# A change to a kernel

A Trainium2 kernel in raw Bass. Each change is traced through the code before it is run; then its result is given, and at the end why.

## The inputs

From the reference program:

~~~python
D_MODEL = 1024
BATCH = 1
SEQ = 256
DEPTH = 1
DEC_BATCH = 1
DEC_SEQ = 1024
PAST_LEN = 128
D_MIX = D_MODEL
POOL_WIDTH = D_MIX // 2
POOL_WINDOWS = (2, 4, 8, 16)
POOL_GROUP = POOL_WIDTH // len(POOL_WINDOWS)
MLSTM_WIDTH = D_MIX - POOL_WIDTH
MLSTM_HEADS = 4
MLSTM_HEAD_DIM = MLSTM_WIDTH // MLSTM_HEADS
CHUNK = 128
N_GATE_COLS = 4 * MLSTM_HEADS
OFF_POOL = 0
OFF_Q = OFF_POOL + POOL_WIDTH
OFF_K = OFF_Q + MLSTM_WIDTH
OFF_V = OFF_K + MLSTM_WIDTH
OFF_O = OFF_V + MLSTM_WIDTH
OFF_G = OFF_O + MLSTM_WIDTH
P_IN = OFF_G + N_GATE_COLS
N_GROUPS = 4
EXPERTS_PER_GROUP = 8
N_EXPERTS = N_GROUPS * EXPERTS_PER_GROUP
TOP_K_INNER = 2
D_EXPERT = D_MODEL // 2
MOE_BLOCK = 128
EPS = 1e-6
kernel_name = "hymba_pool_mlstm_hmoe_encoder"
_drawn_inputs = setup_inputs
def setup_inputs(seed: int = 0) -> dict:
    key = jax.random.key(seed)
    ks = jax.random.split(key, 20)
    f32 = jnp.float32
    nrm = lambda k, shape, s: jax.random.normal(k, shape, f32) * s
    H = MLSTM_HEADS
    i_bias = nrm(ks[6], (DEPTH, 2 * H), 0.1)
    f_bias = jnp.tile(jnp.linspace(3.0, 6.0, H, dtype=f32), 2)[None, :] + nrm(ks[7], (DEPTH, 2 * H), 0.1)
    return {
        "x_prompt": nrm(ks[0], (BATCH, SEQ, D_MODEL), 1.0),
        "x_sample": nrm(ks[1], (DEC_BATCH, DEC_SEQ, D_MODEL), 1.0),
        "norm1_g": 1.0 + nrm(ks[2], (DEPTH, D_MODEL), 0.05),
        "w_in": nrm(ks[3], (DEPTH, D_MODEL, P_IN), D_MODEL ** -0.5),
        "pool_w": nrm(ks[4], (DEPTH, len(POOL_WINDOWS), POOL_GROUP, POOL_GROUP), POOL_GROUP ** -0.5),
        "pool_scale": 1.0 + nrm(ks[5], (DEPTH, POOL_WIDTH), 0.1),
        "gate_b": jnp.concatenate([i_bias, f_bias], axis=-1),
        "head_norm_g": 1.0 + nrm(ks[8], (DEPTH, MLSTM_WIDTH), 0.05),
        "w_out": nrm(ks[9], (DEPTH, D_MIX, D_MODEL), D_MIX ** -0.5),
        "norm2_g": 1.0 + nrm(ks[10], (DEPTH, D_MODEL), 0.05),
        "router_group_w": nrm(ks[11], (DEPTH, D_MODEL, N_GROUPS), D_MODEL ** -0.5),
        "router_group_b": nrm(ks[12], (DEPTH, N_GROUPS), 0.01),
        "router_expert_w": nrm(ks[13], (DEPTH, D_MODEL, N_GROUPS, EXPERTS_PER_GROUP), D_MODEL ** -0.5),
        "router_expert_b": nrm(ks[14], (DEPTH, N_GROUPS, EXPERTS_PER_GROUP), 0.01),
        "expert_w_gate": nrm(ks[15], (DEPTH, N_EXPERTS, D_MODEL, D_EXPERT), D_MODEL ** -0.5),
        "expert_w_up": nrm(ks[16], (DEPTH, N_EXPERTS, D_MODEL, D_EXPERT), D_MODEL ** -0.5),
        "expert_w_down": nrm(ks[17], (DEPTH, N_EXPERTS, D_EXPERT, D_MODEL), D_EXPERT ** -0.5),
        "final_norm_g": 1.0 + nrm(ks[18], (D_MODEL,), 0.05),
    }
def setup_inputs(seed=0):
    import zlib
    import numpy as np
    out = dict(_drawn_inputs(seed))
    spreads = {}
    factors = {'router_group_b': 3.399, 'router_expert_b': 3.554}
    for name, (base, spread) in spreads.items():
        noise = np.random.default_rng([zlib.crc32(name.encode()), seed]).standard_normal(out[name].shape)
        drawn = base * np.exp(spread * noise) if base else spread * noise
        out[name] = __import__('jax').numpy.asarray(drawn.astype(out[name].dtype))
    for name, factor in factors.items():
        out[name] = (out[name] * factor).astype(out[name].dtype)
    return out
~~~

## The kernel

This version passes the check below. Parts that the changes do not touch are left out, as marked.

~~~python
from contextlib import ExitStack
import numpy as np
import concourse.bass as bass
from concourse import mybir
F32 = mybir.dt.float32
F32R = mybir.dt.float32r
BF16 = mybir.dt.bfloat16
I32 = mybir.dt.int32
ALU = mybir.AluOpType
ACT = mybir.ActivationFunctionType
AX = mybir.AxisListType
P = 128
# ... lines 13 to 15 left out
def build(nc, x_prompt, x_sample, norm1_g, w_in, pool_w, pool_scale, gate_b, head_norm_g, w_out,
# ... lines 17 to 21 left out
    NT = T // P
    C0 = S0 // P
    KD = D // P
    NG = pool_w.shape[1]
    WINDOWS = (2, 4, 8, 16)
    H = head_norm_g.shape[1] // P
    PW, MW = NG * P, H * P
# ... lines 29 to 35 left out
    SEGS = [(0, 512), (512, 512), (1024, 256)]
    assert (NT, KD, NG, H, KF, E) == (10, 8, 4, 4, 4, 32) and D == 1024
# ... lines 38 to 40 left out
    pooled_dram = nc.dram_tensor("pooledT", (PW, T), F32).ap()
    ogate_dram = nc.dram_tensor("ogateT", (MW, T), F32).ap()
# ... lines 43 to 59 left out
    edge = const("edge", [P, NG, 16])
    wpool = const("wpool", [P, NG, P])
    pscale = const("pscale", [P, NG])
    hgain = const("hgain", [P, H])
# ... lines 64 to 75 left out
    hstat = const("hstat", [P, 2, NT, H])
# ... lines 77 to 98 left out
    qT = at("qT", Q0, [P, H, T], F32)
    kT = at("kT", Q0 + 20 * KB, [P, H, T], F32)
    v = at("v", Q0 + 40 * KB, [P, NT, H, P + 1], F32)
    PADW = 8 + S0 + 8 + S1 + 8
    pos = [8, 16 + S0]
    u_ext = at("u_ext", Q0, [P, NG, PADW], F32)
    ps_a = at("ps_a", Q0 + 4 * NG * PADW, [P, PADW], F32)
    ps_b = at("ps_b", Q0 + 4 * (NG + 1) * PADW, [P, PADW], F32)
    A0 = Q0 + 4 * (NG + 2) * PADW
# ... lines 108 to 113 left out
    V0 = Q0 + 40 * KB + 4 * NT * H * (P + 1)
# ... lines 115 to 117 left out
    h_fb = at("h_fb", X0, [P, 2, NT, MW], F32)
    wo_hi = at("wo_hi", X0 + 40 * KB, [P, KD, D], F32R)
    state = at("state", X0 + 72 * KB, [P, 2, H, P + 1], F32)
# ... lines 121 to 138 left out
    og = at("og", X0 + 76 * KB, [P, 2, H, P], F32)
# ... lines 140 to 167 left out
    psum = nc.alloc_psum_tensor("psum", [P, 8, 512], F32)
# ... lines 169 to 171 left out
    with ctx:
# ... lines 173 to 179 left out
        pool_step, consts_done, bias_zero, edges_done, gate_slot_zero = (
            sem(n) for n in ("pool_step", "consts_done", "bias_zero", "edges_done", "gate_slot_zero"))
        sq_done, root_done, xn_done, xt_ready, xhi_done, xlo_done = (
            sem(n) for n in ("sq_done", "root_done", "xn_done", "xt_ready", "xhi_done", "xlo_done"))
        pads_zero, whi_done, wlo_done, proj_ready, act_took, gates_took, v_took = (
            sem(n) for n in ("pads_zero", "whi_done", "wlo_done", "proj_ready", "act_took", "gates_took", "v_took"))
# ... lines 186 to 189 left out
        kq_ready, nm_ready, uk_done, wgt_done, s_done, qi_done, kv_ready, rdn_done, state_done, h_done = (
            sem(n) for n in ("kq_ready", "nm_ready", "uk_done", "wgt_done", "s_done", "qi_done", "kv_ready", "rdn_done", "state_done", "h_done"))
        wo_load = [sem(f"wo_load{i}") for i in range(2)]
        wohi_done, wolo_done = sem("wohi_done"), sem("wolo_done")
        c_in = [sem(f"c_in{i}") for i in range(2)]
        g2_in = sem("g2_in")
        xc_in = [sem(f"xc_in{i}") for i in range(2)]
        hsum_done, hss_done, hroot_done, hrecip_done, hn_done, hT_ready, mixf_done, mixhi_done, mixlo_done = (
            sem(n) for n in ("hsum_done", "hss_done", "hroot_done", "hrecip_done", "hn_done", "hT_ready", "mixf_done",
                             "mixhi_done", "mixlo_done"))
        out_ready, x1_done, x1root_done, xn2_done, xn2T_ready, xn2T_done, logits_ready, logits_taken = (
            sem(n) for n in ("out_ready", "x1_done", "x1root_done", "xn2_done", "xn2T_ready", "xn2T_done", "logits_ready",
                             "logits_taken"))
        xn2_out = [sem(f"xn2_out{i}") for i in range(2)]
        list_out = [sem(f"list_out{i}") for i in range(2)]
        chosen_done, rank_ready, slots_done, count_ready, rounds_done, wexp_done, wts_done = (
            sem(n) for n in ("chosen_done", "rank_ready", "slots_done", "count_ready", "rounds_done", "wexp_done",
                             "wts_done"))
        e_load = [sem(f"e_load{i}") for i in range(NST)]
        row_load = [sem(f"row_load{i}") for i in range(2)]
        gx_load = [sem(f"gx_load{i}") for i in range(2)]
        ehi_done, elo_done, piece_used, row_done, rows_copied, ext_ready, exhi_done, exlo_done = (
            sem(n) for n in ("ehi_done", "elo_done", "piece_used", "row_done", "rows_copied",
                             "ext_ready", "exhi_done", "exlo_done"))
        sg_done, h_ready, ht_ready, hthi_done, htlo_done, y_left, y_right, y_out, row_step = (
            sem(n) for n in ("sg_done", "h_ready", "ht_ready", "hthi_done", "htlo_done", "y_left", "y_right", "y_out",
                             "row_step"))
        f_in = [sem(f"f_in{i}") for i in range(NT)]
        f_out, gf_in, f_sum, f_root, f_done = sem("f_out"), sem("gf_in"), sem("f_sum"), sem("f_root"), sem("f_done")
# ... lines 219 to 238 stand in the diff
            if n < 4:
                return
            m = n - 4
            if m < NPROJ and proj[m][0] == "g":
                eng.wait_ge(gates_took, proj[m][2] + 1)
            elif m < NPROJ and proj[m][0] == "o":
                eng.wait_ge(ev_full, place["o", proj[m][1] - O, proj[m][2]] + 1)
            elif m < NPROJ:
                eng.wait_ge(act_took, act_results(m + 1))
            else:
                eng.wait_ge(v_took, m - NPROJ + 1)
        ring = []
        for n, (kind, m, s) in enumerate(proj):
            if kind == "o":
                ring.append(("o", m - O, s))
            for g in mixer_after.get(n, ()):
                ring += [("a", g, s2) for s2 in range(len(SEGS))]
        place = {key: i for i, key in enumerate(ring)}
        def chunk_of(step, back):
            if not back:
                return step
            return C0 - 1 - step if step < C0 else NT - 1 - (step - C0)
        NU = 4 * NT
        def unit(n):
            step, pair, d = n // 4, n // 2 % 2, n % 2
            return step, pair, d, chunk_of(step, d)
        def complete_after(t):
            return 4 * (C0 if t < C0 else max(t, NT - 1 + C0 - t) + 1)
# ... lines 267 to 287 left out
        def _(sp):
            def slice_in(m):
                if m >= 2:
                    sp.wait_ge(wlo_done, m - 1)
                if m == G:
                    sp.wait_ge(gate_slot_zero, 1)
                    for blk in range(4):
                        c = GATES + H * blk
                        sp.dma_start(w_st[:, m % 2, :, 32 * blk:32 * blk + H],
                                     w_in[0, :, c:c + H].rearrange("(p k) n -> p k n", k=KD)).then_inc(w_load[m % 2], 16)
                    return
                first = max(x for x in COL if x <= m)
                c = COL[first] + (m - first) * P
# ... lines 301 to 304 left out
            for dst, src in (
# ... lines 306 to 312 left out
            ):
                sp.dma_start(dst, src).then_inc(consts_in, 16)
            sp.wait_ge(bias_zero, 1)
            for d in range(2):
                for kind in range(2):
                    c = kind * 2 * H + d * H
                    sp.dma_start(gbias[32 * d:32 * d + H, kind:kind + 1],
                                 gate_b[0:1, c:c + H].rearrange("a h -> h a")).then_inc(consts_in, 16)
            for m in range(2, NSL):
                slice_in(m)
            for i in range(KD):
                if i < 2:
                    sp.wait_ge(wlo_done, NSL)
# ... lines 326 to 334 left out
            for i, t in enumerate(order):
                if i >= 2:
                    sp.wait_ge(mixlo_done, i - 1)
                sp.dma_start(mixf[:, i % 2, 0:NG, :], pooled_dram[:, t * P:(t + 1) * P]
# ... lines 339 to 342 left out
            def piece_in(piece, src, d2):
# ... lines 344 to 346 left out
                sp.dma_start(dst if d2 else dst.rearrange("p a n -> p (a n)"), src).then_inc(e_load[slot], 16)
# ... lines 348 to 385 left out
        def _(pool):
# ... lines 387 to 396 left out
            pool.memset(epsc[:, :], EPS).then_inc(consts_done, 1)
            pool.memset(onec[:, :], 1.0).then_inc(consts_done, 1)
            pool.wait_ge(pool_step, 1)
            pool.affine_select(out=ident[:, :], in_=ident[:, :], compare_op=ALU.not_equal, fill=1.0, base=0,
                               pattern=[[-1, P]], channel_multiplier=1).then_inc(consts_done, 1)
            for t in range(3, NT):
                x_in_tile(t)
            pool.memset(zero_row[:, :], 0.0).then_inc(consts_done, 1)
            pool.memset(onesb[:, :], 1.0).then_inc(consts_done, 1)
# ... lines 406 to 409 left out
            pool.affine_select(out=identb[:, :], in_=identb[:, :], compare_op=ALU.not_equal, fill=1.0, base=0,
                               pattern=[[-1, P]], channel_multiplier=1).then_inc(consts_done, 1)
            for d, sign in enumerate((1, -1)):
                pool.affine_select(out=maskb[:, d, :], in_=maskb[:, d, :], compare_op=ALU.is_ge, fill=MASKED, base=0,
                                   pattern=[[sign, P]], channel_multiplier=-sign).then_inc(consts_done, 1)
            pool.affine_select(out=laterb[:, :], in_=laterb[:, :], compare_op=ALU.is_ge, fill=0.0, base=-1,
                               pattern=[[1, P]], channel_multiplier=-1).then_inc(consts_done, 1)
# ... lines 417 to 421 left out
            pool.iota(rowval[:, :, :], pattern=[[T, 2], [P, NT]], base=0, channel_multiplier=1).then_inc(consts_done, 1)
# ... lines 423 to 427 left out
            pool.tensor_copy(ramp[:, :], ramp_i[:, 0:EPG]).then_inc(consts_done, 1)
            pool.tensor_copy(ebase[:, :], ramp_i[:, EPG:EPG + E]).then_inc(consts_done, 1)
            pool.dma_start(list_dram.rearrange("(q n) a -> q (n a)", q=80), sentinel[:, :]).then_inc(list_set, 16)
            for i, (kind, c, s) in enumerate(ring):
                a, n = SEGS[s]
                dram = ogate_dram if kind == "o" else pooled_dram
# ... lines 434 to 481 left out
            n_half = load_half_steps(pool)
            with pool.Fori(1, n_half) as j:
                list_in(2 * j + 1, 1)
                rows_in(2 * j + 1, 1)
                rows_out(2 * j - 2, 0)
                list_in(2 * j + 2, 0)
                rows_in(2 * j + 2, 0)
                rows_out(2 * j - 1, 1)
            rows_out(2 * n_half - 2, 0)
            rows_out(2 * n_half - 1, 1)
        @block.tensor
        def _(pe):
            def product3(out, a, b, start, stop):
                (a_hi, a_lo), (b_hi, b_lo) = a, b
                pe.matmul(out, a_hi, b_hi, start=start, stop=False)
                pe.matmul(out, a_hi, b_lo, start=False, stop=False)
                return pe.matmul(out, a_lo, b_hi, start=False, stop=stop)
            def picks(r):
                return row_picks[:, r:r + 1].broadcast_to([P, P])
            def one_row(row):
                return ident[0:64, row:row + 1].broadcast_to([64, P])
            def x_transposes(t):
                pe.wait_ge(xn_done, t + 1)
                if t >= 2:
                    pe.wait_ge(xlo_done, t - 1)
                for k in range(KD):
                    last = pe.transpose(psum[:, 4 + 2 * (t % 2) + k // 4, (k % 4) * P:(k % 4 + 1) * P],
                                        xn[:, t % 2, k:D:KD], ident[:, :])
                last.then_inc(xt_ready, 1)
# ... lines 511 to 516 stand in the diff
                    j = 3 * g + s - 4
                    if j >= 0:
                        pe.wait_ge(ev_full, place["a", j // 3, j % 3] + 1)
                    out = psum[:, 4 + (3 * g + s) % 4, :]
                    a, n = SEGS[s]
                    parts = [(0, 0, S0), (S0, 1, a + n - S0)] if s == 0 else [(0, 1, n)]
                    for col, seq, m in parts:
                        first = pos[seq] + a + col - (S0 if seq else 0)
                        last = pe.matmul(out[:, col:col + m], wpool[:, g, :], u_ext[:, g, first:first + m],
                                         start=True, stop=True)
                    last.then_inc(mixer_ready, 1)
            pe.wait_ge(consts_in, 16 * 11)
            for n, (kind, m, s) in enumerate(proj):
                a, length = SEGS[s]
                pe.wait_ge(wlo_done, m + 1)
                pe.wait_ge(xlo_done, (a + length) // P)
                bank_free(pe, n)
                for k in range(KD):
# ... lines 535 to 542 stand in the diff
                    pe.wait_ge(ev_full, place["a", NG - 1, 2] + 1)
                    pe.wait_ge(rows_ready, 1)
                    for c in range(NT):
                        for kind, row in enumerate((g_m, g_i, g_b)):
                            o = (c % 3) * 108 + kind * 36
                            last = pe.transpose(psum[:, 4 + c // 3, o:o + 36], row[0:36, c * P:(c + 1) * P],
                                                ident[0:36, 0:36])
                    last.then_inc(turned, 1)
                    for r in range(2 * H):
                        last = pe.matmul(psum[:, 7, 256 + r * NT:256 + (r + 1) * NT], one_row(32 * (r // H) + r % H), mlast[:, :],
                                         start=True, stop=True)
                    last.then_inc(dec_ready, 1)
            for t in range(NT):
                n = NPROJ + t
                if t == 0:
                    pe.wait_ge(wlo_done, NSL)
                bank_free(pe, n)
                for k in range(KD):
                    tok = slice(t * P, (t + 1) * P)
                    last = product3(psum[:, n % 4, :], (xT_hi[:, k, tok], xT_lo[:, k, tok]),
                                    (w_hi[:, :, k, :], w_lo[:, :, k, :]), k == 0, k == KD - 1)
                last.then_inc(proj_ready, 1)
            def unit_scores(n):
                step, pair, d, ck = unit(n)
                tok = slice(ck * P, (ck + 1) * P)
                heads = (2 * pair, 2 * pair + 1)
                if n >= 2:
                    pe.wait_ge(qi_done, n - 1)
                for hh_, h in enumerate(heads):
# ... lines 572 to 576 left out
                for hh_, h in enumerate(heads):
                    out = psum[:, 4 * d + 1, hh_ * P:(hh_ + 1) * P]
                    pe.matmul(out, identb[:, :], maskb[:, d, :], start=True, stop=False)
                    pe.matmul(out, picks(d * H + h), negm[:, tok], start=False, stop=True)
                for hh_, h in enumerate(heads):
                    last = pe.matmul(psum[:, 4 * d + 1, (2 + hh_) * P:(3 + hh_) * P],
                                     picks(d * H + h), e_inter[:, tok], start=True, stop=True)
# ... lines 584 to 609 left out
            def h_transposes(i):
# ... lines 611 to 613 left out
                for k in range(H):
# ... lines 615 to 653 left out
            pe.wait_ge(consts_done, N_CONST)
# ... lines 655 to 723 left out
            last_i = 2 * n_half - 1
            down(lambda c: last_piece(last_i, c), last_i)
        @block.scalar
        def _(act):
            steps = [0]
            def link(ins):
                steps[0] += 1
                ins.then_inc(act_step, 1)
                act.wait_ge(act_step, steps[0])
            def w_part(m):
                act.wait_ge(w_load[m % 2], 16 * (m // 2 + 1 + (3 if m >= G and m % 2 == G % 2 else 0)))
                if m >= 4:
                    act.wait_ge(proj_ready, last_use[m - 4])
                act.activation(w_hi[:, m % 4, :, :], w_st[:, m % 2, :, :], ACT.Copy).then_inc(whi_done, 1)
            def x_part(t):
                act.wait_ge(xt_ready, t + 1)
                b = 4 + 2 * (t % 2)
                for half in range(2):
                    ins = act.activation(xT_hi[:, 4 * half:4 * half + 4, t * P:(t + 1) * P],
                                         psum[:, b + half, :].rearrange("p (k n) -> p k n", k=4), ACT.Copy)
                ins.then_inc(xhi_done, 1)
            def ring_slot(i):
                if i >= 4:
                    act.wait_ge(ev_out[i % 4], 16 * (i // 4))
            def take(n):
                kind, m, s = proj[n]
                a, length = SEGS[s]
                src = psum[:, n % 4, 0:length]
# ... lines 752 to 761 stand in the diff
                    ring_slot(i)
                    act.activation(ev[:, i % 4, 0:length], src, ACT.Sigmoid).then_inc(ev_full, 1)
                elif kind == "k":
                    if m == K and s == 0:
                        act.wait_ge(dec_ready, 1)
                        act.activation(g_e[:, :], g_e[:, :], ACT.Exp).then_inc(e_inter_exp, 1)
                        act.wait_ge(e_inter_exp, 1)
                        act.activation(e_inter[0:64, :], g_e[:, :], ACT.Copy).then_inc(e_inter_hi, 1)
                        act.wait_ge(e_inter_done, 1)
# ... lines 771 to 779 stand in the diff
                    act.activation(g_e[:, :], g_e[:, :], ACT.Ln, bias=onec[0:64, :], scale=1.0).then_inc(g_ln, 1)
                for g in mixer_after.get(n, ()):
                    for s2 in range(len(SEGS)):
                        i = place["a", g, s2]
                        ring_slot(i)
                        act.wait_ge(mixer_ready, 3 * g + s2 + 1)
                        act.activation(ev[:, i % 4, 0:SEGS[s2][1]], psum[:, 4 + (3 * g + s2) % 4, 0:SEGS[s2][1]],
                                       ACT.Copy, scale=pscale[:, g:g + 1]).then_inc(ev_full, 1)
            act.wait_ge(consts_done, 2)
            for t in range(NT):
                act.wait_ge(x_load[t % 3], 16 * (t // 3 + 1))
                act.activation(junk[:, :], x_in[:, t % 3, :], ACT.Square,
                               accum_out=stat[:, 0, t:t + 1]).then_inc(sq_done, 1)
# ... lines 793 to 805 stand in the diff
            act.wait_ge(turned, 1)
            act.wait_ge(dec_ready, 1)
            for b in range(4):
                cs = min(3, NT - 3 * b)
                for kind in range(3):
                    for d in range(2):
                        src = psum[:, 4 + b, 0:cs * 108].rearrange("p (c r) -> p c r", c=cs)
                        o = kind * 36 + 32 * d
                        act.activation(cols[:, 3 * b:3 * b + cs, kind, d * H:(d + 1) * H], src[:, :, o:o + H],
                                       ACT.Exp if kind else ACT.Copy)
            act.activation(decay[:, :, :], psum[:, 7, 256:256 + 2 * H * NT].rearrange("p (r c) -> p r c", r=2 * H),
                           ACT.Exp).then_inc(cols_done, 1)
            for t in range(NT):
                act.wait_ge(proj_ready, NPROJ + t + 1)
                src = psum[:, (NPROJ + t) % 4, :].rearrange("p (h n) -> p h n", h=H)
                if t == 0:
                    act.wait_ge(v_ones, 1)
                act.activation(v[:, t, 0:H - 1, 0:P], src[:, 1:H, :], ACT.Copy)
                act.activation(v[:, t, H - 1, 0:P], src[:, 0, :], ACT.Copy).then_inc(v_took, 1)
            for i in range(4):
                act.wait_ge(ev_out[i], 16 * len(ring[i::4]))
            act.wait_ge(cols_done, 1)
            def head_squares(i):
                t = order[i]
                act.wait_ge(hsum_done, i + 1)
                for h in range(H):
                    ins = act.activation(h_fb[:, 1, t, h * P:(h + 1) * P], h_fb[:, 0, t, h * P:(h + 1) * P],
                                         ACT.Square, accum_out=hstat[:, 0, i, h:h + 1])
                ins.then_inc(hss_done, 1)
            squared = 0
            for n in range(NU):
# ... lines 837 to 843 left out
                for hh_ in range(2):
                    r = d * H + 2 * pair + hh_
                    ins = act.activation(uk[:, d, hh_, :], psum[:, 4 * d, hh_ * P:(hh_ + 1) * P], ACT.Copy,
# ... lines 847 to 851 left out
                for hh_ in range(2):
                    r = d * H + 2 * pair + hh_
# ... lines 854 to 856 left out
                if n % 4 == 3 and step < KD:
                    i = step
                    act.wait_ge(wo_load[i % 2], 16 * (i // 2 + 1))
                    act.activation(wo_hi[:, i, :], w_st[:, i % 2, :, :].rearrange("p k n -> p (k n)"),
                                   ACT.Copy).then_inc(wohi_done, 1)
            def head_roots(first, stop):
                act.wait_ge(hss_done, stop)
                act.activation(hstat[:, 1, first:stop, :], hstat[:, 0, first:stop, :], ACT.Sqrt, bias=epsc[:, :],
                               scale=1.0 / P).then_inc(hroot_done, 1)
            def norm_heads(i):
# ... lines 867 to 869 left out
                for h in range(H):
                    ins = act.activation(h_fb[:, 0, t, h * P:(h + 1) * P], h_fb[:, 0, t, h * P:(h + 1) * P], ACT.Copy,
                                         scale=hstat[:, 1, i, h:h + 1])
                ins.then_inc(hn_done, 1)
            def mix_hi_part(i):
# ... lines 875 to 877 left out
                act.activation(mix_hi[:, i % 2, :, :], mixf[:, i % 2, :, :], ACT.Copy).then_inc(mixhi_done, 1)
# ... lines 879 to 885 left out
            def xn2T_part(i):
# ... lines 887 to 889 left out
                for half in range(2):
                    ins = act.activation(xn2T[:, 4 * half:4 * half + 4, :],
                                         psum[:, 5 + half, :].rearrange("p (k n) -> p k n", k=4), ACT.Copy)
# ... lines 893 to 915 left out
            def hi_part(piece):
# ... lines 917 to 919 left out
                act.activation(e_hi[:, r, :, :], e_st[:, slot, :, :], ACT.Copy).then_inc(ehi_done, 1)
            def ex_hi_part(i, b):
                act.wait_ge(ext_ready, i + 1)
                for half in range(2):
                    ins = act.activation(ex_hi[:, b, 4 * half:4 * half + 4, :],
                                         psum[:, 2 + half, :].rearrange("p (k n) -> p k n", k=4), ACT.Copy)
                ins.then_inc(exhi_done, 1)
            def ht_hi_part(i):
                act.wait_ge(ht_ready, i + 1)
                act.activation(ht_hi[:, :, :], psum[:, 6, :].rearrange("p (k n) -> p k n", k=KF),
                               ACT.Copy).then_inc(hthi_done, 1)
            def y_half(i, b, whole):
                act.wait_ge(piece_used, whole)
                act.activation(yo[:, b, 0:512], psum[:, 4, :], ACT.Copy).then_inc(y_left, 1)
# ... lines 934 to 979 left out
        def _(dve):
# ... lines 981 to 985 left out
            def w_part(m):
                dve.wait_ge(whi_done, m + 1)
                dve.tensor_tensor(w_lo[:, m % 4, :, :], w_st[:, m % 2, :, :], w_hi[:, m % 4, :, :].bitcast(F32),
                                  ALU.subtract).then_inc(wlo_done, 1)
                if m == G - 2:
                    dve.wait_ge(wlo_done, m + 1)
                    dve.memset(w_st[:, G % 2, :, :], 0.0).then_inc(gate_slot_zero, 1)
            def x_part(t):
                dve.wait_ge(xhi_done, t + 1)
                b = 4 + 2 * (t % 2)
                for half in range(2):
                    k = slice(4 * half, 4 * half + 4)
                    ins = dve.tensor_tensor(xT_lo[:, k, t * P:(t + 1) * P],
                                            psum[:, b + half, :].rearrange("p (k n) -> p k n", k=4),
                                            xT_hi[:, k, t * P:(t + 1) * P].bitcast(F32), ALU.subtract)
                ins.then_inc(xlo_done, 1)
            for first, width in ((0, 8), (pos[0] + S0, 8), (pos[1] + S1, 8)):
                ins = dve.memset(u_ext[:, :, first:first + width], 0.0)
            ins.then_inc(pads_zero, 1)
            dve.wait_ge(g1_in, 16)
            for t in range(NT):
                dve.wait_ge(root_done, t + 1)
                link(dve.reciprocal(stat[:, 1, t:t + 1], stat[:, 1, t:t + 1]))
                if t >= 2:
                    dve.wait_ge(xt_ready, t - 1)
                dve.scalar_tensor_tensor(out=xn[:, t % 2, :], in0=x_in[:, t % 3, :], scalar=stat[:, 1, t:t + 1],
                                         in1=g1_b[:, :], op0=ALU.mult, op1=ALU.mult).then_inc(xn_done, 1)
                if t >= 1:
                    x_part(t - 1)
                if 2 <= t < 6:
                    w_part(t - 2)
# ... lines 1017 to 1023 stand in the diff
                lo, hi, cur = 1, PADW, 0
                while 2 * r < w:
                    lo, hi = lo + r, hi - r
                    link(dve.tensor_tensor(bufs[1 - cur][:, lo:hi], bufs[cur][:, lo - r:hi - r],
                                           bufs[cur][:, lo + r:hi + r], ALU.add))
                    cur, r = 1 - cur, 2 * r
                sums = bufs[cur]
                for seq, length in enumerate((S0, S1)):
                    for c, e in ((pos[seq], 0), (pos[seq] + length - 8, 8)):
                        ins = dve.tensor_tensor(sums[:, c:c + 8], sums[:, c:c + 8], edge[:, g, e:e + 8], ALU.mult)
                link(ins)
                for seq, length in enumerate((S0, S1)):
                    a = pos[seq]
                    ins = dve.scalar_tensor_tensor(out=u_ext[:, g, a:a + length], in0=sums[:, a:a + length],
                                                   scalar=1.0 / w, in1=u_ext[:, g, a:a + length],
                                                   op0=ALU.mult, op1=ALU.subtract)
                ins.then_inc(pooled, 1)
            def by_direction(fn):
                fn(slice(0, 32), slice(0, T), slice(0, T))
                ins = None
                for a, b in ((0, S0), (S0, T)):
                    rev = slice(b - 1, a - 1 if a else None, -1)
                    ins = fn(slice(32, 64), slice(a, b), rev)
                return ins
            def turn(dst, src):
                return by_direction(lambda r, o, i: dve.tensor_copy(dst[r, o], src[r, i]))
            def ends(x):
                return x[:, :].rearrange("p (c n) -> p c n", n=P)[:, :, P - 1]
            def starts(x):
                return x[:, :].rearrange("p (c n) -> p c n", n=P)[:, :, 0]
            def per_chunk(x):
                return x[:, :].unsqueeze(2).broadcast_to([64, NT, P])
            def chunked(x):
                return x[:, :].rearrange("p (c n) -> p c n", n=P)
            def gates_in(s, n):
                a, length = SEGS[s]
                dve.wait_ge(proj_ready, n + 1)
                if s == 0:
                    dve.wait_ge(consts_in, 16 * 11)
                dve.tensor_scalar(g_i[:, a:a + length], psum[0:64, n % 4, 0:length], gbias[:, 0:1], None, ALU.add)
                dve.tensor_scalar(g_f[:, a:a + length], psum[64:P, n % 4, 0:length], gbias[:, 1:2], None,
# ... lines 1065 to 1070 stand in the diff
                link(turn(g_e, g_i))
                for c in range(NT):
# ... lines 1073 to 1078 stand in the diff
                b_end, move = ends(g_f), starts(g_b)
                dve.tensor_copy(move[:, 1:C0], b_end[:, 0:C0 - 1])
                link(dve.tensor_copy(move[:, C0 + 1:NT], b_end[:, C0:NT - 1]))
                for a, b in ((0, S0), (S0, T)):
                    ins = dve.tensor_tensor_scan(g_m[:, a:b], g_b[:, a:b], g_e[:, a:b], 0.0, ALU.add, ALU.max)
                link(ins)
                m_end = ends(g_m)
# ... lines 1086 to 1092 stand in the diff
                    out=negm[64 + r.start:64 + r.stop, o], in0=g_m[r, i], scalar=-1.0, in1=negm[r, o].bitcast(F32),
                    op0=ALU.mult, op1=ALU.subtract))
                for d in range(2):
                    dve.tensor_tensor(row_picks[:, d * H:(d + 1) * H], ident[:, 32 * d:32 * d + H],
                                      ident[:, 64 + 32 * d:64 + 32 * d + H], ALU.add)
                dve.tensor_tensor(chunked(g_i), per_chunk(mprev), chunked(g_m), ALU.subtract)
                link(dve.scalar_tensor_tensor(out=g_b[:, :], in0=g_f[:, :], scalar=-1.0, in1=g_m[:, :],
                                              op0=ALU.mult, op1=ALU.subtract))
                link(dve.tensor_tensor(chunked(g_f), chunked(g_e), per_chunk(mlast), ALU.subtract))
                link(turn(g_m, g_e))
                link(turn(g_e, g_i))
                link(turn(g_i, g_b))
                turn(g_b, g_f)
# ... lines 1106 to 1126 stand in the diff
            dve.memset(v[:, :, :, P:P + 1], 1.0).then_inc(v_ones, 1)
            dve.wait_ge(proj_ready, NPROJ + NT)
            dve.memset(state[:, :, :, :], 0.0).then_inc(state_zero, 1)
            def pair_of(x):
                return x[:, 0:2 * (P + 1)].rearrange("p (h n) -> p h n", h=2)
            def weighted(n):
                step, pair, d, ck = unit(n)
                tok = slice(ck * P, (ck + 1) * P)
                dve.wait_ge(wgt_done, n + 1)
                if n >= 2:
                    dve.wait_ge(kv_ready, n - 1)
                dve.tensor_tensor(sT[:, d, :, :], psum[:, 4 * d, 2 * P:4 * P].rearrange("p (h n) -> p h n", h=2),
                                  wgt[:, d, :, :], ALU.mult).then_inc(s_done, 1)
                dve.tensor_tensor(qi[:, d, :, :], qT[:, 2 * pair:2 * pair + 2, tok],
                                  psum[:, 4 * d + 1, 2 * P:4 * P].rearrange("p (h n) -> p h n", h=2),
                                  ALU.mult).then_inc(qi_done, 1)
            def heads_out(n):
                step, pair, d, ck = unit(n)
                r = d * H + 2 * pair
                dve.wait_ge(kv_ready, n + 1)
                num = pair_of(psum[:, 4 * d + 2, :])
                wait(dve, h_done, n - 1)
                link(dve.tensor_tensor(dn[:, d, :], num[:, :, P], cols[:, ck, 1, r:r + 2], ALU.max))
                link(dve.scalar_tensor_tensor(out=dn[:, d, :], in0=num[:, :, P], scalar=-1.0,
                                              in1=dn[:, d, :], op0=ALU.mult, op1=ALU.max))
                dve.reciprocal(rdn[:, d, :], dn[:, d, :]).then_inc(rdn_done, 1)
                if carries(step):
                    for hh_ in range(2):
                        ins = dve.scalar_tensor_tensor(
# ... lines 1156 to 1176 left out
            def mix(i):
# ... lines 1178 to 1180 left out
                for k in range(H):
                    ins = dve.scalar_tensor_tensor(out=mixf[:, b, NG + k, :], in0=psum[:, 4, k * P:(k + 1) * P],
# ... lines 1183 to 1250 left out
            def head_reciprocal(part, first, stop):
                dve.wait_ge(hroot_done, part)
                dve.reciprocal(hstat[:, 1, first:stop, :], hstat[:, 1, first:stop, :]).then_inc(hrecip_done, 1)
            dve.wait_ge(consts_done, N_CONST)
# ... lines 1255 to 1381 left out
def kernel(**inputs):
# ... lines 1383 to 1388 left out
    for name in _INS:
        a = _np.ascontiguousarray(inputs[name])
        arrays[f"in_{name}_dram"] = a
        args.append(nc.dram_tensor(f"in_{name}_dram", a.shape, _mybir.dt.from_np(a.dtype), kind="ExternalInput").ap())
    for i, name in enumerate(("x_prompt", "x_sample")):
        args.append(nc.dram_tensor(f"out_{i}_dram", inputs[name].shape, _mybir.dt.float32, kind="ExternalOutput").ap())
# ... lines 1395 to 1397 left out
~~~

## The check

Each version is built for the chip and then run in the instruction-level simulator with its race detector on. The run must end, and the outputs must be finite and agree with the reference within bounds. A version can fail by a data race, a semaphore race, a deadlock, NaN or inf, wrong values, a read of memory that it has not written, or a refusal by the build. The simulator fills memory that was never written with NaN and refuses most reads of bytes that still belong to an earlier tile. The race detector takes semaphore waits and drains, with what follows from them, as order. Queue order serves between TensorE's matmuls and transposes, except in the row-tile case below; on another engine it does not order a compute instruction's write after an earlier compute instruction's read, whatever the distance. It also counts as data races, when nothing orders them, two engines on one PSUM bank and 32-partition quadrant, reads included; two matmuls from different row tiles of one tiling mode into one bank and quadrant; and two Pool instructions in which different Q7 cores both read or both write the same 16 partitions, the cores being counted from each operand's start partition. A wait on an engine's compute instruction covers its earlier compute instructions. Most reads of SBUF or PSUM bytes last written under another tensor's name are refused, padding included.

## Change 1, to the kernel above

~~~diff
--- before.py
+++ after.py
@@ -219,20 +219,27 @@
         pool_past = sem("pool_past")
         dve_step, act_step = sem("dve_step"), sem("act_step")
         block = ctx.enter_context(nc.Block())
-        U, G, O, K, Q, VV = 0, NG, NG + 1, NG + 1 + H, NG + 1 + 2 * H, NG + 1 + 3 * H
+        U, G, U_LAST, O, K, Q, VV = 0, NG - 1, NG, NG + 1, NG + 1 + H, NG + 1 + 2 * H, NG + 1 + 3 * H
         NSL = VV + H
-        COL = {U: 0, Q: PW, K: PW + MW, VV: PW + 2 * MW, O: PW + 3 * MW}
+        COL = {U: 0, U_LAST: (NG - 1) * P, Q: PW, K: PW + MW, VV: PW + 2 * MW, O: PW + 3 * MW}
         GATES = PW + 4 * MW
         N_EDGE = sum(w - 1 for w in WINDOWS)
         N_CONST = 12
         proj, mixer_after = [], {}
-        for first, count, kind in ((U, NG, "u"), (G, 1, "g"), (O, H, "o"), (K, H, "k"), (Q, H, "q")):
-            for s in range(len(SEGS)):
+        NS = len(SEGS)
+        proj += [("u", U + c, 0) for c in range(NG - 1)]
+        proj += [("g", G, s) for s in range(NS)]
+        proj += [("u", U + c, s) for s in range(1, NS) for c in range(NG - 1)]
+        for first, count, kind in ((U_LAST, 1, "u"), (O, H, "o"), (K, H, "k"), (Q, H, "q")):
+            for s in range(NS):
                 proj += [(kind, first + c, s) for c in range(count)]
                 if kind == "o" and s < 2:
                     mixer_after[len(proj) - 1] = (2 * s, 2 * s + 1)
         NPROJ = len(proj)
         last_use = {m: n + 1 for n, (_, m, _) in enumerate(proj)}
+        parts_after = {}
+        for m in range(NSL - 4):
+            parts_after.setdefault(max(last_use[x] for x in range(m + 1)) - 1, []).append(m + 4)
         def act_results(n):
             return sum(kind in "ukq" for kind, _, _ in proj[:n])
         def bank_free(eng, n):
@@ -511,6 +518,7 @@
             pe.wait_ge(consts_done, 3)
             for t in range(4):
                 x_transposes(t)
+            transposed_after = {0: (4,), 1: (5, 6), 2: (7, 8), 3: (9,)}
             def mix_pooled(g):
                 pe.wait_ge(pooled, g + 1)
                 for s in range(len(SEGS)):
@@ -535,8 +543,8 @@
                     last = product3(psum[:, n % 4, 0:length], (w_hi[:, m % 4, k, :], w_lo[:, m % 4, k, :]),
                                     (xT_hi[:, k, a:a + length], xT_lo[:, k, a:a + length]), k == 0, k == KD - 1)
                 last.then_inc(proj_ready, 1)
-                if n < NT - 4:
-                    x_transposes(4 + n)
+                for t in transposed_after.get(n, ()):
+                    x_transposes(t)
                 for g in mixer_after.get(n, ()):
                     mix_pooled(g)
                 if kind == "o" and n + 1 < NPROJ and proj[n + 1][0] == "k":
@@ -752,10 +760,11 @@
                 if kind != "g":
                     act.wait_ge(proj_ready, n + 1)
                 if kind == "u":
+                    g = min(m, NG - 1)
                     act.wait_ge(pads_zero, 1)
                     parts = [(0, pos[0], S0), (S0, pos[1], length - S0)] if s == 0 else [(0, pos[1] + a - S0, length)]
                     for col, first, w in parts:
-                        ins = act.activation(u_ext[:, m, first:first + w], src[:, col:col + w], ACT.Copy)
+                        ins = act.activation(u_ext[:, g, first:first + w], src[:, col:col + w], ACT.Copy)
                     ins.then_inc(act_took, 1)
                 elif kind == "o":
                     i = place["o", m - O, s]
@@ -771,9 +780,9 @@
                     act.activation(kT[:, m - K, a:a + length], src, ACT.Copy, scale=float(P) ** -0.5).then_inc(act_took, 1)
                 elif kind == "q":
                     act.activation(qT[:, m - Q, a:a + length], src, ACT.Copy).then_inc(act_took, 1)
-                if s == len(SEGS) - 1 and m + 4 < NSL:
-                    w_part(m + 4)
-                if kind == "o" and m == O + 1 and s == 0:
+                for m2 in parts_after.get(n, ()):
+                    w_part(m2)
+                if proj[n - 2][0] == "g" and kind == "u" and proj[n - 1][0] == "u":
                     act.wait_ge(g_abs, 1)
                     act.activation(g_e[:, :], g_e[:, :], ACT.Exp).then_inc(g_exp, 1)
                     act.wait_ge(g_exp, 1)
@@ -793,13 +802,12 @@
                 act.wait_ge(sq_done, t + 1)
                 act.activation(stat[:, 1, t:t + 1], stat[:, 0, t:t + 1], ACT.Sqrt, bias=epsc[:, :],
                                scale=1.0 / D).then_inc(root_done, 1)
-                if t == NT - 1:
-                    take(0)
+                if t >= NT - 2:
+                    take(t - NT + 2)
                 if t >= 1:
                     x_part(t - 1)
                 if 2 <= t < 6:
                     w_part(t - 2)
-            take(1)
             x_part(NT - 1)
             for n in range(2, NPROJ):
                 take(n)
@@ -1017,7 +1025,7 @@
             x_part(NT - 1)
             def pool_group(g):
                 w = WINDOWS[g]
-                dve.wait_ge(act_took, 2 * NG + g + 1)
+                dve.wait_ge(act_took, act_results(last_use[g if g < NG - 1 else U_LAST]))
                 wait(dve, pooled, g)
                 src, bufs, r = u_ext[:, g, :], (ps_a, ps_b), 1
                 link(dve.tensor_tensor(ps_a[:, 1:PADW], src[:, 0:PADW - 1], src[:, 1:PADW], ALU.add))
@@ -1065,6 +1073,7 @@
                                   ALU.add).then_inc(gates_took, 1)
             def gate_rows():
                 dve.wait_ge(g_ln, 1)
+                dve.wait_ge(consts_done, 4)
                 link(dve.scalar_tensor_tensor(out=g_f[:, :], in0=g_f[:, :], scalar=0.0, in1=g_e[:, :],
                                               op0=ALU.min, op1=ALU.subtract))
                 turn(g_b, g_f)
@@ -1073,6 +1082,7 @@
                     ins = dve.tensor_tensor_scan(g_f[:, c * P:(c + 1) * P], g_b[:, c * P:(c + 1) * P],
                                                  zero_row[:, :], 0.0, ALU.add, ALU.add)
                 link(ins)
+            def gate_rows_stabilised():
                 dve.tensor_tensor(g_e[:, :], g_e[:, :], g_f[:, :], ALU.subtract)
                 dve.memset(mprev[:, :], 0.0)
                 link(dve.memset(g_b[:, :], 0.0))
@@ -1086,7 +1096,6 @@
                 for a, b in ((0, C0), (C0, NT)):
                     dve.tensor_tensor(mprev[:, a + 1:b], m_end[:, a:b - 1], b_end[:, a:b - 1], ALU.add)
                 link(dve.tensor_copy(mlast[:, :], m_end))
-                dve.wait_ge(consts_done, 3)
                 dve.wait_ge(list_set, 16)
                 link(by_direction(lambda r, o, i: dve.tensor_scalar(negm[r, o], g_m[r, i], -1.0, None, ALU.mult)))
                 by_direction(lambda r, o, i: dve.scalar_tensor_tensor(
@@ -1106,21 +1115,26 @@
                 dve.tensor_tensor(mlast[:, :], mprev[:, :], mlast[:, :], ALU.subtract).then_inc(rows_ready, 1)
             for n, (kind, m, s) in enumerate(proj):
                 if kind == "g":
+                    if s == 0:
+                        dve.wait_ge(xlo_done, NT)
                     gates_in(s, n)
                 if kind == "k" and m == K and s == 0:
                     dve.wait_ge(e_inter_hi, 1)
                     dve.tensor_tensor(e_inter[64:P, :], g_e[:, :], e_inter[0:64, :].bitcast(F32),
                                       ALU.subtract).then_inc(e_inter_done, 1)
-                if s == len(SEGS) - 1 and m + 4 < NSL:
-                    w_part(m + 4)
-                if kind == "g" and s == len(SEGS) - 1:
+                for m2 in parts_after.get(n, ()):
+                    w_part(m2)
+                if kind == "g" and s == NS - 1:
                     dve.wait_ge(gates_took, 3)
                     dve.scalar_tensor_tensor(out=g_e[:, :], in0=g_f[:, :], scalar=-1.0, in1=g_f[:, :],
                                              op0=ALU.mult, op1=ALU.min).then_inc(g_abs, 1)
+                    gate_rows()
+                if n + 1 == last_use[NG - 2]:
+                    gate_rows_stabilised()
                     dve.wait_ge(edges_done, N_EDGE)
                     pool_group(0)
                     pool_group(1)
-                    gate_rows()
+                if n + 1 == last_use[U_LAST]:
                     pool_group(2)
                     pool_group(3)
             dve.wait_ge(e_inter_done, 1)
~~~

### Trace

1. The hunks in order.
- Setup: slices renumbered (U 0..2, G=3, U_LAST=4, O=5, K=9, Q=13, VV=17, NSL=21); `COL` gains U_LAST; `proj` reordered; `parts_after` is new.
- PE: `transposed_after` spreads x_transposes 4..9 (banks 4 to 7, xt_ready).
- ACT `take`: u_ext index `g`; w_part placement; g_abs/g_exp/g_ln block moved.
- ACT prologue: take(0) at t=8, take(1) at t=9.
- DVE: `pool_group` wait on act_took; `gate_rows` split in two, with waits consts_done 4 (new), consts_done 3 (removed) and xlo_done NT (new); w_part placement; pool groups moved.

2. The list by hand.
- n=0..2 are u0..u2 at s=0; 3..5 are g at s=0..2; 6..8 are u0..u2 at s=1; 9..11 the same at s=2; 12..14 are slice 4.
- o is 15..26, k is 27..38, q is 39..50. NPROJ=51, as before.
- mixer_after is {18:(0,1), 22:(2,3)}.
- last_use: 0→10, 1→11, 2→12, 3→6, 4→15, 5..8→24..27, 9→36, 16→51.
- parts_after: 9→[4], 10→[5], 11→[6,7], 14→[8], 23..26→9..12, 35..38→13..16, 47..50→17..20. Every part from 4 to 20 appears once, in rising order, so the counts whi_done and wlo_done still name slices.

3. Do the weights come from the right columns and slots?
- Slice 4 takes c = COL[4] = 384, the fourth pool group. Slices 0..2 take 0, 128, 256. Slice 3 goes through the `m == G` branch before COL is used.
- The gate slot is now w_st slot 1. The memset comes in DVE w_part(G-2)=w_part(1), after wlo_done 2, so ACT's and DVE's reads of slice 1 are finished. SP waits wlo_done 2 and gate_slot_zero before its four DMAs.
- ACT waits for m=3: 16*(1+1+3)=80 = 16 (slice 1) + 64. For m=5: 96; m=7: 112. For even m the 3 is absent: m=4 gives 48 for slices 0, 2, 4. All equal the full totals.
- VV=17 keeps V in slots 1, 2, 3, 0, which ACT's head rotation expects.

4. Can a weight slot be overwritten while PE still needs it? ACT w_part(4) waits proj_ready 10, the end of u0 at s=2. w_part(7) waits last_use[3]=6, also at n=11, where ACT has already waited 12. DVE's w_lo write follows whi_done. That closes.

5. Does the prologue deadlock?
- PE: transposes 0..3, then n=0 (wlo 1, xlo 4). xlo 4 comes from DVE t=4, which needs root_done 5 and xhi 4 from ACT t=4, which needs xt_ready 4. These are available.
- After n=0, transposes 4 need xn_done 5 (DVE t=4). ACT t=5 x_part(4) gets xt_ready 5, then w_part(3).
- After n=1, tiles 5 and 6 need xn_done 7 (DVE t=6), which needs xt_ready 5 and ACT's root 7. DVE x_part(5) comes after xn 6, so the wait xlo_done 5 (tile 4) for tile 6 is met at t=5.
- After n=2, tiles 7 and 8: xn_done 9 needs DVE t=8, root_done 9. ACT's sqrt at t=8 stands before take(0), and take(0) needs proj_ready 1 and pads_zero 1. Tile 8 needs xlo_done 7, DVE t=7.
- n=3 needs wlo 4, which DVE did at t=5. Tile 9 follows: xn_done 10 needs root_done 10, ACT t=9, before take(1) (proj_ready 2). Nothing waits backwards.
- n=4 (xlo 8) and n=5 (xlo 10) come after all transposes, and no later u at s=1 or 2 precedes them.

6. Banks 0..3.
- n=4 waits act_took 1, n=5 waits 2, n=6 waits act_results(3)=3.
- n=7..9 wait gates_took 1, 2, 3.
- n=10 waits act_results(7)=4 (takes 0, 1, 2, 6); n=12 waits 6.
- ACT does not touch a bank in its g takes. Every reader is released before PE rewrites the bank, which matters since the Trainium skill's PSUM page makes a same bank and quadrant overlap an error.
- Banks 4..7: mix_pooled starts after n=18, and PE passed xlo_done 10 at n=5, so the transposes' readers are done.

7. Does DVE at n=5 hang in `gate_rows` on g_ln?
- ACT's condition needs n-2 g, n-1 u, n u: only n=7 (n=6 has proj[5]=g at n-1, n=8 has proj[6]=u). Negative indices at n=0 and 1 give q.
- take(7) needs proj_ready 8; PE n=7 needs gates_took 1, already given at n=3. g_abs is incremented before gate_rows, so ACT proceeds to g_ln. No part or pool result is awaited in between.

8. gate_rows without the earlier edges_done wait: is zero_row written?
- Printed Pool order: epsc 1, onec 2, ident 3, zero_row 4. The twelve printed increments equal N_CONST, so none is hidden. `dve.wait_ge(consts_done, 4)` covers zero_row, and ident for row_picks.
- x_in_tile calls precede zero_row but depend only on the x stage.

9. Early gate rows against overlays: gates at n=3 could meet x-stage memory. The addresses of g_*, x_in and xn are left out. `dve.wait_ge(xlo_done, NT)` means xhi, xt_ready and xn_done are all complete, hence ACT's squares and PE's reads of xn too. g_b and mprev now precede edges_done; whether a Pool scratch shares them cannot be seen. negm still follows list_set.

10. Split hazards.
- The last scan is linked before gate_rows returns, so `g_e - g_f` sees completed data. w_part 4 to 7 between touches w_st, w_hi and w_lo only.
- rows_ready falls at n=11, before PE needs it after n=26. Pool groups run after it and use ps_a, ps_b and u_ext, separate by their printed addresses from A0 on.

11. Pool groups.
- pool_group(0) waits act_results(10)=7, take 9. Group 1 waits 8, group 2 waits 9, group 3 waits act_results(15)=12, take 14.
- `g = min(m, NG - 1)` maps slice 4 to group 3 and leaves 0..2.
- DVE at n=14 does w_part(8) first, which PE n=18 needs (wlo 9). pooled 1, 2 are reached at n=11 and 3, 4 at n=14; PE mixes at 18 and 22. ACT's u takes through 14 need no pooled result, so no cycle forms.
- kT and qT overlay u_ext and ps_a: first written at take 27 and later, after ACT took mixer_ready 12 at n=22.

12. Tail: parts 17..20 at n=47..50 supply wlo_done 21 for V. bank_free at n=51 to 54 uses act_results of q, later v_took. e_inter's exchange at n=27 has DVE past n=26, whose w_part(12) matches ACT's. `place` entries follow the new mixer keys.

13. Weighing: no failing step was found. The riskiest access is the early read of zero_row and write of the gate rows, closed by the waits consts_done 4 and xlo_done NT; the residue is the unprinted addresses. The forecast is a pass.

Verdict before the run: it passes the check (chance of passing: 86 in 100).

### Result

The version passed the check.

## Why change 1 passed

A near version failed with a data race:

~~~text
RaceCondition: Single-core race (core 0)
READ(zero_row_54) without proper synchronization with prior op WRITE(zero_row_54) which is Pool instruction #22, but this READ is only synchronized with Pool instructions through #14.
Prior Instruction I-586 :  PL Memset out=[dt.float32@zero_row_54_set:[[128, 64], [1, 128]]] mode=Const constant=0  update:S[consts_done]++1
[cut]
~~~

From that version to this one:

~~~diff
--- before.py
+++ after.py
@@ -1074,4 +1074,5 @@
             def gate_rows():
                 dve.wait_ge(g_ln, 1)
+                dve.wait_ge(consts_done, 4)
                 link(dve.scalar_tensor_tensor(out=g_f[:, :], in0=g_f[:, :], scalar=0.0, in1=g_e[:, :],
                                               op0=ALU.min, op1=ALU.subtract))
@@ -1096,5 +1097,4 @@
                     dve.tensor_tensor(mprev[:, a + 1:b], m_end[:, a:b - 1], b_end[:, a:b - 1], ALU.add)
                 link(dve.tensor_copy(mlast[:, :], m_end))
-                dve.wait_ge(consts_done, 3)
                 dve.wait_ge(list_set, 16)
                 link(by_direction(lambda r, o, i: dve.tensor_scalar(negm[r, o], g_m[r, i], -1.0, None, ALU.mult)))
~~~

The riskiest edit runs `gate_rows()` straight after the last gate segment. Before the change, it followed `dve.wait_ge(edges_done, N_EDGE)` and two pool groups. That wait likely ordered the `zero_row` read in the passing kernel, but the edge writers are left out. Now `edges_done` is waited for only after `gate_rows_stabilised()`, so the scan in `gate_rows`, which takes `zero_row[:, :]`, needs its own order.

`dve.wait_ge(consts_done, 4)` gives it. Pool's printed increments run epsc 1, onec 2, ident 3, zero_row 4, and all twelve equal `N_CONST`, so 4 cannot be met before the memset is complete.

The near version lacks that line. Its message names the memset I-586, Pool instruction #22, and says the read is ordered only through #14. It does not print the reading instruction; it is likely the scan, the only printed reader of `zero_row`.

The deciding rule is the check's: semaphore waits and drains, with what follows from them, count as order. On a chip the unordered read could have found stale bytes; not run there. The rest holds in the simulator: each weight part waits for its slot's last use, and `xlo_done` NT closes the x stage before the first gate read.

The trace in hindsight. The forecast was right. Step 8 decided it: it asked whether `zero_row` is written without the edges wait and closed it with the count of 4, the very line that the near version lacks. Recounted: `parts_after`, `last_use`, the bank waits, the `w_load` totals 80, 96 and 112, the g_abs trip n=7 and act_results 7, 8, 9 and 12 all agree with the code. Step 9 rested on left-out addresses, and step 8's remark on `x_in_tile` on a left-out body. The pass settles the doubt about a Pool scratch shared with `g_b` or `mprev` for the simulator only.

To carry over. When a block is moved ahead of a semaphore wait, list every constant that it reads and find which wait now orders each one's writer, counting the writer's increments in program order.
